# A change to a kernel

A Trainium2 kernel in raw Bass. Each change is traced through the code before it is run; then its result is given, and at the end why.

## The inputs

From the reference program:

~~~python
D_MODEL = 1024
BATCH = 1
SEQ = 2048
DEPTH = 1
DEC_BATCH = 8
DEC_SEQ = 8
PAST_LEN = 1024
PAGE_SIZE = 128
D_MIX = D_MODEL
H_M = 5
HD_M = 128
D_M = H_M * HD_M
H_A = 6
HD_A = 64
D_A = H_A * HD_A
CONV_W = 4
MLSTM_CHUNK = 64
DILATED_PATTERNS = ((128, 1), (512, 4), (2048, 16))
MAX_WINDOW = 2048
D_FF = ((8 * D_MODEL + 767) // 768) * 256
N_IN = 4 * D_M + 2 * H_M + 3 * D_A
EPS = 1e-6
kernel_name = "hymba_mlstm_dilated_swa_decoder_step"
_drawn_inputs = setup_inputs
def setup_inputs(seed: int = 0) -> dict:
    key = jax.random.key(seed)
    ks = jax.random.split(key, 24)
    f32 = jnp.float32
    wb = min(MAX_WINDOW, PAST_LEN)
    def nrm(k, shape, s=1.0):
        return s * jax.random.normal(k, shape, f32)
    return {
        "x_prompt": nrm(ks[0], (BATCH, SEQ, D_MODEL)),
        "x_sample": nrm(ks[1], (DEC_BATCH, DEC_SEQ, D_MODEL)),
        "cache_kv": nrm(ks[2], (DEPTH, DEC_BATCH, wb, 2, H_A, HD_A)),
        "state_C": nrm(ks[3], (DEPTH, DEC_BATCH, H_M, HD_M, HD_M), 0.05),
        "state_n": nrm(ks[4], (DEPTH, DEC_BATCH, H_M, HD_M), 0.1),
        "state_m": nrm(ks[5], (DEPTH, DEC_BATCH, H_M), 0.5),
        "state_conv": nrm(ks[6], (DEPTH, DEC_BATCH, CONV_W - 1, 2 * D_M)),
        "g_mix_pre": 1.0 + nrm(ks[7], (DEPTH, D_MODEL), 0.02),
        "g_mix_post": 1.0 + nrm(ks[8], (DEPTH, D_MODEL), 0.02),
        "g_ffn_pre": 1.0 + nrm(ks[9], (DEPTH, D_MODEL), 0.02),
        "g_ffn_post": 1.0 + nrm(ks[10], (DEPTH, D_MODEL), 0.02),
        "w_in": nrm(ks[11], (DEPTH, D_MODEL, N_IN), D_MODEL ** -0.5),
        "b_gates": jnp.concatenate(
            [nrm(ks[12], (DEPTH, H_M), 0.1),
             jnp.linspace(3.0, 6.0, H_M, dtype=f32)[None] + nrm(ks[13], (DEPTH, H_M), 0.1)], axis=-1),
        "w_conv": nrm(ks[14], (DEPTH, CONV_W, 2 * D_M), CONV_W ** -0.5),
        "g_mh": 1.0 + nrm(ks[15], (DEPTH, D_M), 0.02),
        "w_out": nrm(ks[16], (DEPTH, D_MIX, D_MODEL), D_MIX ** -0.5),
        "w_gate": nrm(ks[17], (DEPTH, D_MODEL, D_FF), D_MODEL ** -0.5),
        "w_up": nrm(ks[18], (DEPTH, D_MODEL, D_FF), D_MODEL ** -0.5),
        "w_down": nrm(ks[19], (DEPTH, D_FF, D_MODEL), D_FF ** -0.5),
    }
def setup_inputs(seed=0):
    import zlib
    import numpy as np
    out = dict(_drawn_inputs(seed))
    spreads = {}
    factors = {'g_mix_post': 3.604, 'g_ffn_pre': 3.429, 'g_ffn_post': 5.047, 'g_mh': 3.737}
    for name, (base, spread) in spreads.items():
        noise = np.random.default_rng([zlib.crc32(name.encode()), seed]).standard_normal(out[name].shape)
        drawn = base * np.exp(spread * noise) if base else spread * noise
        out[name] = __import__('jax').numpy.asarray(drawn.astype(out[name].dtype))
    for name, factor in factors.items():
        out[name] = (out[name] * factor).astype(out[name].dtype)
    return out
~~~

## The kernel

This version passes the check below. Parts that the changes do not touch are left out, as marked.

~~~python
from contextlib import ExitStack
import concourse.bass as bass
from concourse import mybir
F32 = mybir.dt.float32
BF16 = mybir.dt.bfloat16
ALU = mybir.AluOpType
ACT = mybir.ActivationFunctionType
ds = bass.ds
P = 128
D_MODEL = 1024
SEQ = 2048
DEC_BATCH = 8
DEC_SEQ = 8
PAST_LEN = 1024
H_M, HD_M = 5, 128
H_A, HD_A = 6, 64
D_M = H_M * HD_M
D_A = H_A * HD_A
CONV_W = 4
HIST = CONV_W - 1
# ... lines 21 to 24 left out
TILES = SEQ // P
SAMPLE_TILE = TILES
KT = D_MODEL // P
CHUNK = 512
CHUNKS = [(c * CHUNK, CHUNK) for c in range(SEQ // CHUNK)] + [(SEQ, NSAMP)]
NC = len(CHUNKS)
# ... lines 31 to 34 left out
PAIRS = H_A // 2
# ... lines 36 to 43 left out
CACHE_TILES = FAR_TILES + NEAR_TILES
KEYS = CACHE_TILES * P + DEC_SEQ
HT = H_A * DEC_SEQ
# ... lines 47 to 57 left out
class Sems:
    def __init__(self, nc):
        self._nc, self._taken = nc, []
    def new(self, *names):
        made = [self._nc.alloc_semaphore(name=n) for n in names]
        self._taken += made
        return made
# ... lines 65 to 79 left out
def product(pe, out, w_hi, w_lo, x_hi, x_lo, first, last, in_parts=False):
# ... lines 81 to 83 left out
DILATIONS = (1, 4, 16)
# ... lines 85 to 88 left out
VROW = 2 * 2 * (HD_A + 1)
def pattern_units():
    units = []
    for pair in range(PAIRS):
        for pat, dil in enumerate(DILATIONS):
# ... lines 94 to 102 left out
CLASSES = DILATIONS[2]
RUN = (P // CLASSES, P * DILATIONS[1] // CLASSES, P)
# ... lines 105 to 109 left out
def key_order(pat):
    run = RUN[pat]
    return [(n % run) * (P // run) + n // run for n in range(P)]
def query_tile(tokens, pat, r, b):
    dil = DILATIONS[pat]
    return tokens.rearrange("p (i r) -> p r i", r=dil)[:, r, b * P:(b + 1) * P]
def cached_rows(queue, g, tile, loaded, b, first):
    cols = slice(first, first + D_A)
    far = g.cache_kv[ds(b, 1), 0:FAR, cols].rearrange("o (f n r) c -> (o f) n r c", f=FAR_TILES, r=FAR_STRIDE)
    for f in range(FAR_TILES):
        queue.dma_start(tile[:, f, :], far[f, :, 0:DEC_SEQ, :]).then_inc(loaded, 16)
    near = g.cache_kv[ds(b, 1), FAR:, cols].rearrange("o (t p) c -> p (o t) c", p=P)
    queue.dma_start(tile[:, FAR_TILES:CACHE_TILES, :], near).then_inc(loaded, 16)
def stage_inputs_and_prompt_attention(nc, g, sems):
# ... lines 124 to 127 left out
    n_units = len(units)
    per_pair = n_units // PAIRS
    n_q, n_rows = NC, TILES + 1
    sequence_end = [max(u for u in range(n_units) if units[u][0:2] == (pair, pat)) + 1
# ... lines 132 to 138 stand in the diff
    stores_before = lambda slot, step: (step - slot + STAGES - 1) // STAGES
    with ExitStack() as ctx:
        sb = lambda n, s, d=F32, to=ctx: to.enter_context(nc.sbuf_tensor(n, s, d))
        pb = lambda n, w=CHUNK, to=ctx: to.enter_context(nc.psum_tensor(n, [P, w], F32))
        keys = g.a_keys[:, :].bitcast(BF16).rearrange("p (i q a n) -> p i q a n", i=2, q=PAIRS, a=2)
        k_hi, k_lo = keys[:, 0, :, :, :], keys[:, 1, :, :, :]
        raw_gates, raw_q, raw_kv = [g.a_w_raw[:, :, c0:c1] for c0, c1 in
                                    ((0, N_GATES), (N_GATES, N_GATES + D_A), (N_GATES + D_A, N_GATES + 3 * D_A))]
        q_area = [sb(f"a_x_then_q_st{i}", [P, NTOK]) for i in range(2)]
        q_st = [area[:, :].bitcast(BF16).rearrange("p (a n) -> p a n", a=2) for area in q_area]
        x = [q_area[i // 2][:, i % 2 * D_MODEL:(i % 2 + 1) * D_MODEL] for i in range(X_SLOTS)]
        gate_rows = [area[:, 2 * D_MODEL:] for area in q_area]
        xn_area = sb("a_xn_then_q_cls", [P, SEQ])
# ... lines 152 to 159 left out
        ps_q = [turned_then_q[:, i * CHUNK:(i + 1) * CHUNK] for i in range(2)]
        with ExitStack() as rows_scope:
# ... lines 162 to 164 left out
            kv = [sb(f"a_kv{i}", [P, 2 * D_A], to=rows_scope) for i in range(2)]
            vb = [g.a_vb[:, i * PAIRS * VROW:(i + 1) * PAIRS * VROW].rearrange("p (q i a c) -> p q i a c", q=PAIRS, i=2, a=2)
                  for i in range(2)]
            ps_k = [pb(f"a_ps_k{i}", to=rows_scope) for i in range(2)]
            ps_v = [pb(f"a_ps_v{i}", to=rows_scope) for i in range(2)]
            ps_kt = pb("a_ps_kt", 2 * CHUNK, rows_scope)
        v = [sb(f"a_v{i}", [P, TILES, VROW], BF16) for i in range(2)]
# ... lines 172 to 180 left out
        x_in = sems.new(*(f"a_x_in{i}" for i in range(X_SLOTS)))
        (gain_in, ident_in, gate_bias_in, pads_zeroed, power_ready, ss_ready, ms_ready, rstd_ready, xn_ready, turned_ready, hi_ready,
         turned_free, q_hi_split, q_split, gate_copied, gate_kept) = sems.new(
            "a_gain_in", "a_ident_in", "a_gate_bias_in", "a_pads_zeroed", "a_power_ready", "a_ss_ready", "a_ms_ready", "a_rstd_ready",
            "a_xn_ready", "a_turned_ready", "a_hi_ready", "a_turned_free", "a_q_hi_split", "a_q_split", "a_gate_copied", "a_gate_kept")
# ... lines 186 to 192 stand in the diff
         kv_done, k_turned, k_high, k_done, s_ready, s_done, exp_done, p_turned, p_high, p_done, pv_done, o_kept, q_sorted, low_kept) = sems.new(
# ... lines 194 to 219 stand in the diff
        with nc.Block() as block:
            @block.sync
            def _(sp):
                def load_x(t):
                    if t >= X_SLOTS:
                        sp.wait_ge(xn_ready, t - X_SLOTS + 1)
                    src = g.x_prompt[t * P:(t + 1) * P, :] if t < TILES else g.x_sample
                    sp.dma_start(x[t % X_SLOTS][0:rows_of(t), :], src).then_inc(x_in[t % X_SLOTS], 16)
# ... lines 228 to 244 left out
                for t in range(n_rows):
                    s, n = t % 2, rows_of(t)
                    if t + 6 < n_rows:
                        load_x(t + 6)
                    sp.wait_ge(rows_act, t + 1)
                    sp.wait_ge(kv_done, t + 1)
                    dst = g.kv_prompt[t * P:(t + 1) * P, :] if t < TILES else g.kv_sample
# ... lines 252 to 274 stand in the diff
                    sp.wait_ge(o_kept, 2 * step + 2)
                    sp.wait_ge(low_kept, 2 * step + 2)
                    rows = g.comb_dram[pat, :, pair * 2 * ROW:(pair + 1) * 2 * ROW]
                    rows = rows.rearrange("(b i r) c -> i b r c", i=P, r=dil)
                    dst = rows[:, 0, r0:r0 + n, :] if pat == 2 else rows[:, b0:b0 + n, r0, :]
                    src = stage[step % STAGES][:, 0:n, :, :].rearrange("p j a c -> p j (a c)")
                    sp.dma_start(dst, src).then_inc(store[step % STAGES], 16)
                    k = sequence_of(2 * step)
                    if k == len(sequence_end) - 1 and 2 * step == sequence_end[k - 1]:
                        sp.wait_ge(q_ready, PAIRS * n_q)
# ... lines 285 to 295 stand in the diff
            def _(pool):
                def sort_queries(pair, part):
                    if part == 0:
                        pool.wait_ge(q_done, (pair + 1) * n_q)
                        if pair:
                            pool.wait_ge(s_ready, pair * per_pair)
                    a, here = part // 4, slice(part % 4 * CLASSES // 4, (part % 4 + 1) * CLASSES // 4)
                    nc.gpsimd.tensor_copy(q_cls[:, a, :].rearrange("p (r i) -> p r i", r=CLASSES)[:, here, :],
                                          in_classes(q_st[pair % 2][:, a, 0:SEQ])[:, here, :]).then_inc(q_sorted, 1)
                def keep_low(u):
                    pair, pat, a, q_tiles = units[u]
                    step, n = u // 2, len(q_tiles)
                    if u % 2 == 0 and step >= STAGES:
                        pool.wait_ge(store[step % STAGES], step // STAGES * 16)
                    pool.wait_ge(s_done, u + 1)
                    nc.gpsimd.tensor_copy(stage[step % STAGES][:, 0:n, a, HD_A + 1], low[:, u % LOWS, 0:n]).then_inc(low_kept, 1)
# ... lines 312 to 324 left out
                    inverse_rms(t)
                for u in range(n_units):
                    keep_low(u)
# ... lines 328 to 339 stand in the diff
                    n = rows_of(t)
                    pe.wait_ge(xn_ready, t + 1)
                    if t:
# ... lines 343 to 346 left out
                def rows(t, ks=range(KT)):
# ... lines 348 to 353 left out
                    toks = slice(t * P, t * P + n)
                    for k in ks:
                        if t < 2:
                            pe.wait_ge(w_split, k + 1)
                        for out, cols in ((ps_k[s], slice(0, D_A)), (ps_v[s], slice(D_A, 2 * D_A + N_GATES))):
                            mm = product(nc.tensor, out[0:n, 0:cols.stop - cols.start], g.act_hi[:, k, toks], g.act_lo[:, k, toks],
# ... lines 360 to 377 left out
                def queries(pair, i, ks):
# ... lines 379 to 381 left out
                    if 0 in ks and nth >= 2:
                        pe.wait_ge(q_done, nth - 1)
                    cols = slice(pair * P, (pair + 1) * P)
# ... lines 385 to 389 left out
                def scores(u):
                    pair, pat, a, q_tiles = units[u]
                    if u % per_pair == 0:
                        pe.wait_ge(q_done, (pair + 1) * n_q if pair else 1)
                    if u == AHEAD:
                        pe.wait_ge(q_done, n_q)
# ... lines 396 to 400 left out
                    for r, b in q_tiles:
                        n = len(key_blocks(pat, r, b))
                        q = (q_cls[:, a, r * P:(r + 1) * P] if pat == 2 else
                             query_tile(q_st[pair % 2][:, a, 0:SEQ], pat, r, b))
                        for k, first in ((k_hi, True), (k_lo, False)):
                            mm = nc.tensor.matmul(ps_s[u % 2][:, at:at + n * P], q, key_run(k[:, pair, a, :], pat, r, b + 1 - n, n),
                                                  start=first, stop=not first)
                        at += n * P
                    mm.then_inc(s_ready, 1)
                def turn_probs(u):
                    pair, pat, a, q_tiles = units[u]
                    n = sum(len(key_blocks(pat, r, b)) for r, b in q_tiles)
# ... lines 413 to 418 left out
                    mm.then_inc(p_turned, 1)
                def weigh_values(u):
                    pair, pat, a, q_tiles = units[u]
# ... lines 422 to 429 stand in the diff
                    at = 0
                    for j, (r, b) in enumerate(q_tiles):
                        out = ps_o[u % 2][:, j * (HD_A + 1):(j + 1) * (HD_A + 1)]
                        blocks = key_blocks(pat, r, b)
                        for i, (kr, kb) in enumerate(blocks):
                            tile = v[k % 2][:, kb * DILATIONS[pat] + kr, :].rearrange("p (i a c) -> p i a c", i=2, a=2)
                            here = slice(at, at + P)
                            mm = product(nc.tensor, out, pt_hi[u % PT][:, here], pt_lo[u % PT][:, here], tile[:, 0, a, :],
                                         tile[:, 1, a, :], i == 0, i == len(blocks) - 1)
                            at += P
                    mm.then_inc(pv_done, 1)
# ... lines 441 to 477 left out
            def _(act):
# ... lines 479 to 502 left out
                def keep_rows(t):
# ... lines 504 to 510 left out
                    if t < TILES:
                        twice = ps_k[s][:, 0:D_A].rearrange("p (h d) -> p h d", h=H_A).unsqueeze(2).to_broadcast([P, H_A, 2, HD_A])
                        nc.scalar.activation(k_twice[s][:, :].rearrange("p (h i d) -> p h i d", h=H_A, i=2), twice,
                                             ACT.Copy).then_inc(rows_act, 1)
                    else:
                        nc.scalar.activation(kv[s][0:n, 0:D_A], ps_k[s][0:n, 0:D_A], ACT.Copy).then_inc(rows_act, 1)
                def keep_keys(t):
                    if t == 0:
# ... lines 519 to 534 stand in the diff
                    at = 0
                    for j, (r, b) in enumerate(q_tiles):
                        n = len(key_blocks(pat, r, b)) * P
                        here = probs[u % PROBS][:, at:at + n]
                        last = nc.scalar.activation(here, here, ACT.Exp, bias=low[:, u % LOWS, j:j + 1], scale=-1.0)
                        at += n
                    last.then_inc(exp_done, 1)
                def keep_probs(u):
                    pair, pat, a, q_tiles = units[u]
                    n = sum(len(key_blocks(pat, r, b)) for r, b in q_tiles) * P
                    act.wait_ge(p_turned, u + 1)
                    if u >= PT:
                        act.wait_ge(pv_done, u - PT + 1)
                    nc.scalar.activation(pt_hi[u % PT][:, 0:n], ps_t[u % 2][:, 0:n], ACT.Copy).then_inc(p_high, 1)
                def keep_output(u):
                    pair, pat, a, q_tiles = units[u]
                    n = len(q_tiles)
                    act.wait_ge(pv_done, u + 1)
# ... lines 553 to 557 left out
                def soften(part, step):
                    cols = SOFT_PARTS[part]
                    soft, f_rows = g.gates[SOFT_ROW:, cols], g.gates[F_GATE_ROW:GATE_ROWS, cols]
                    if step:
                        act.wait_ge(g.soft_done, part * 3 + step)
                    else:
                        act.wait_ge(gate_kept, -(-cols.stop // P))
# ... lines 565 to 598 left out
                keep_queries(0, 0)
                keep_gates(TILES)
                soften(1, 0)
                keep_queries(0, 1)
                soften(1, 1)
                keep_queries(0, 2)
# ... lines 605 to 607 left out
                for i in range(3, n_q):
                    keep_queries(0, i)
                keep_probs(0)
                for u in range(n_units):
                    if u + 2 < n_units:
                        exponentials(u + 2)
# ... lines 614 to 621 stand in the diff
                    nc.vector.memset(vb[s][:, :, 0, :, HD_A:], 1.0).then_inc(zeroed, 1)
                    nc.vector.memset(vb[s][:, :, 1, :, HD_A:], 0.0).then_inc(zeroed, 1)
                dve.wait_ge(zeroed, 4)
                def scale(t):
# ... lines 626 to 629 left out
                def keep_lower(t):
                    cols = slice(t * P, t * P + rows_of(t))
                    dve.wait_ge(hi_ready, t + 1)
                    nc.vector.tensor_tensor(g.act_lo[:, :, cols], turned[:, :, 0:rows_of(t)], g.act_hi[:, :, cols],
# ... lines 634 to 639 left out
                def split_q(half):
                    ks = slice(half * KT // 2, (half + 1) * KT // 2)
# ... lines 642 to 644 left out
                def keep_rows(t):
# ... lines 646 to 658 left out
                        return
                    nc.vector.tensor_copy(kv[s][0:n, D_A:], ps_v[s][0:n, 0:D_A]).then_inc(rows_dve, 1)
                    dve.wait_ge(rows_act, t + 1)
                    once = k_twice[s][:, :].rearrange("p (h i d) -> p h i d", h=H_A, i=2)[:, :, 0, :]
# ... lines 663 to 669 stand in the diff
                    nc.vector.tensor_tensor(vb[s][:, :, 1, :, 0:HD_A], rows, vb[s][:, :, 0, :, 0:HD_A], ALU.subtract).then_inc(v_done, 1)
                def keep_keys(t):
                    if t == TILES:
                        dve.wait_ge(k_turned, t + 1)
                        nc.vector.tensor_copy(g.k_new[:, :], ps_kt[:, 0:PAIRS * NSAMP]).then_inc(k_done, 1)
# ... lines 675 to 695 stand in the diff
                    if u == 0 or sequence_of(u - 1) != k:
                        dve.wait_ge(bias_in[k % 2], (k // 2 + 1) * 16)
                    if u >= LOWS:
                        dve.wait_ge(low_kept, u - LOWS + 1)
# ... lines 700 to 703 left out
                    for j, (r, b) in enumerate(q_tiles):
                        n = len(key_blocks(pat, r, b)) * P
                        off = BAND[pat] - n
                        last = nc.vector.tensor_tensor_reduce(
# ... lines 708 to 710 left out
                    last.then_inc(s_done, 1)
                def keep_probs(u):
                    pair, pat, a, q_tiles = units[u]
                    n = sum(len(key_blocks(pat, r, b)) for r, b in q_tiles) * P
                    dve.wait_ge(p_high, u + 1)
                    if u >= PT:
                        dve.wait_ge(pv_done, u - PT + 1)
# ... lines 718 to 727 left out
                for k in range(3, KT):
                    split(k)
                    if k == 6:
                        scale(2)
# ... lines 732 to 734 left out
                scale(3)
                keep_rows(0)
                for t in range(1, n_rows):
# ... lines 738 to 741 left out
                    if t + 3 < n_rows:
                        scale(t + 3)
                    if t + 3 == n_rows:
                        nc.vector.memset(g.q_pairs[:, :], 0.0)
                keep_keys(n_rows - 1)
                for i in range(3):
# ... lines 748 to 754 stand in the diff
                    keep_queries(0, i)
                mask_scores(2)
                keep_probs(0)
                for u in range(n_units):
                    if u + AHEAD < n_units:
# ... lines 760 to 767 stand in the diff
TAB_GAIN = TAB_CONV + 2 * CONV_W
TAB_HIST = TAB_GAIN + 1
TAB_N = TAB_HIST + 2 * DEC_BATCH * HIST
TAB = TAB_N + DEC_BATCH
K_SCALE = HD_M ** -0.5
ROW_W, ROW_E, ROW_M = 32, 64, 96
def stage_sample_and_gates(nc, g, sems):
    NEW = CACHE_TILES * P
    BIG = CHUNK // P
    with ExitStack() as ctx:
# ... lines 778 to 812 left out
        (k_in1, v_in0, v_in1, k_turned, big_hi, small_hi, big_done, small_done, q_high, ready, s_ready, s_done, exp_done,
         rden_done, p_done, p_turned, p_kept, o_ready, o_kept, o_turned, o_hi, o_lo) = sems.new(
# ... lines 815 to 817 left out
        (tab_in, carries_in, zeroed, gates_turned, tables_done, f_copied, lf_done, m_done, b_done, ends_done, decay_log,
         decay_exp, rows_exp, log_u_done, u_done, log_w_done, log_e_done, own_done, decay_ready, tok_ready, tok_done, out_dma) = sems.new(
# ... lines 820 to 822 left out
        k_in, v_in = [g.s_k_in0, k_in1], [v_in0, v_in1]
# ... lines 824 to 826 left out
        TOK_BANKS = [ps_big[0], ps_big[1], ps_small[1], ps_big[0], ps_big[1]]
# ... lines 828 to 832 left out
        with nc.Block() as block:
            @block.sync
            def _(sp):
                def keys(b):
                    cached_rows(sp, g, k_raw[b % 2], k_in[b % 2], b, 0)
                def values(b):
                    cached_rows(sp, g, v[b % 2], v_in[b % 2], b, D_A)
                    sp.dma_start(v[b % 2][0:DEC_SEQ, CACHE_TILES, :], g.kv_sample[ds(b * DEC_SEQ, DEC_SEQ), D_A:])\
                        .then_inc(v_in[b % 2], 16)
# ... lines 842 to 879 left out
            def _(pe):
# ... lines 881 to 909 left out
                def turn_k(b, slot, nth, pair):
# ... lines 911 to 915 left out
                    for tile in range(CACHE_TILES):
                        to = ps_big[bank] if tile < BIG else ps_small[bank]
# ... lines 918 to 941 left out
                def attend(b, slot, nth, more):
# ... lines 943 to 960 left out
                    for pair in range(PAIRS):
                        cols = slice(pair * P, (pair + 1) * P)
# ... lines 963 to 985 left out
            def _(act):
# ... lines 987 to 997 left out
                def token_row(at, src):
                    act.wait_ge(zeroed, 3)
                    scale = -1.0 if at == ROW_M else 1.0
                    nc.scalar.activation(stack[at:at + H_M, :], src, ACT.Exp, scale=scale).then_inc(rows_exp, 1)
                def attend(b, slot, nth, more):
                    act.wait_ge(p_turned, b + 1)
                    new = CACHE_TILES * HT
                    nc.scalar.activation(p_t[slot][:, 0:new], ps_p[:, 0:new], ACT.Copy)
                    nc.scalar.activation(p_t[slot][0:DEC_SEQ, new:], ps_p[0:DEC_SEQ, new:new + HT], ACT.Copy).then_inc(p_kept, 1)
# ... lines 1007 to 1031 left out
                for a in range(2):
                    rows = slice(a * HD_A, (a + 1) * HD_A)
                    out = ps_o[rows, 0:DEC_BATCH * HT].rearrange(by_head, q=PAIRS, a=2, t=DEC_SEQ)
                    for pair in range(PAIRS):
                        to = mix_a_hi[rows, pair * NSAMP:(pair + 1) * NSAMP].rearrange("p (b t) -> p b t", t=DEC_SEQ)
                        nc.scalar.activation(to, out[:, a, pair, :, :], ACT.Copy).then_inc(o_hi, 1)
            @block.vector
            def _(dve):
# ... lines 1040 to 1073 left out
                def keep_tables():
# ... lines 1075 to 1082 left out
                    for j in range(2):
                        at = TAB_HIST + j * DEC_BATCH * HIST
                        last = nc.vector.tensor_copy(tab[:, :, at:at + DEC_BATCH * HIST], hist[:, j, :, :])
                    last.then_inc(tables_done, 1)
# ... lines 1087 to 1096 left out
                def sample_maxima():
                    for s in range(DEC_BATCH):
                        here = slice(SEQ + s * DEC_SEQ, SEQ + (s + 1) * DEC_SEQ)
# ... lines 1100 to 1135 left out
                def keep_tokens(i):
# ... lines 1137 to 1139 left out
                    src = TOK_BANKS[i][0:n, 0:len(group) * P].rearrange("p (t q r) -> p r t q", t=len(group), q=TAB_SIZE)
                    dst = tab[0:n, :, group[0] * TAB_SIZE:(group[-1] + 1) * TAB_SIZE]
                    nc.vector.tensor_copy(dst.rearrange("p h (t q) -> p h t q", q=TAB_SIZE), src[:, 0:H_M, :, :]).then_inc(tok_done, 1)
# ... lines 1143 to 1180 left out
                for a in range(2):
                    rows = slice(a * HD_A, (a + 1) * HD_A)
                    out = ps_o[rows, 0:DEC_BATCH * HT].rearrange(by_head, q=PAIRS, a=2, t=DEC_SEQ)
                    for pair in range(PAIRS):
                        here = slice(pair * NSAMP, (pair + 1) * NSAMP)
# ... lines 1186 to 1189 left out
def pattern_rows(queue, g, tile, loaded, t):
    queue.dma_start(tile[:, :, :].rearrange("p (a h) c -> p a (h c)", a=len(DILATIONS)),
                    g.comb_dram[:, ds(t * P, P), :].rearrange("a p c -> p a c")).then_inc(loaded, 16)
def stage_mlstm(nc, g, sems):
# ... lines 1194 to 1197 left out
    with ExitStack() as ctx:
# ... lines 1199 to 1242 left out
        w_in = [g.m_w_in0, *sems.new("m_w_in1")]
        conv_dma = sems.new("m_conv_dma0", "m_conv_dma1")
        u_in, us_in, const_in, c_in, c_store, n_store, cp_store, np_store = sems.new(
            "m_u_in", "m_us_in", "m_const_in", "m_c_in", "m_c_store", "m_n_store", "m_cp_store", "m_np_store")
        g.last_stores = [(n_store, cp_store, np_store), (c_store,)]
        (w_hi_done, w_split, set_up, power_ready, hd_ready, u_ready, unit_ready, unit_kept, first_tap, taps_done, y_ready,
# ... lines 1249 to 1251 left out
         ml_done, fin_ready, fin_kept) = sems.new(
# ... lines 1253 to 1269 left out
        SAMPLE_COL = TILES * TAB_SIZE
# ... lines 1271 to 1277 left out
        with nc.Block() as block:
            @block.sync
            def _(sp):
# ... lines 1281 to 1288 left out
                for h in heads:
# ... lines 1290 to 1302 left out
                    for j in range(2):
                        sp.wait_ge(conv_kept, h * 2 + j + 1)
                        cols = slice(h * P + j * D_M, (h + 1) * P + j * D_M)
# ... lines 1306 to 1328 left out
            def _(pe):
# ... lines 1330 to 1370 left out
                def chunk(h, t):
                    s, here, base = t % 2, slice(t * P, (t + 1) * P), h * n_steps
# ... lines 1373 to 1470 left out
                def mix(tile, step, banks, with_high, with_low):
# ... lines 1472 to 1476 left out
                    for half, bank in enumerate(banks):
                        cols = slice(half * CHUNK, (half + 1) * CHUNK)
# ... lines 1479 to 1498 left out
            def _(act):
# ... lines 1500 to 1504 left out
                def keep_unit(h, i):
# ... lines 1506 to 1521 left out
                    nc.scalar.activation(y[i % 2][:, :], z[c % 2][:, 0:CHUNK], ACT.Copy,
                                         scale=hd[:, TAB_CONV + j * CONV_W:TAB_CONV + j * CONV_W + 1]).then_inc(first_tap, 1)
                def tanh_unit(h, i):
# ... lines 1525 to 1527 left out
                    nc.scalar.activation(th[i % 2][:, 0:n], y[i % 2][:, 0:n], ACT.Tanh,
                                         scale=1.0 if j == 0 else 1.0 / K_SCALE).then_inc(th_ready, 1)
# ... lines 1530 to 1534 left out
                def keep_rows(h, t):
                    act.wait_ge(rows_ready, h * n_all + t + 1)
                    if t < TILES:
                        after(act, hn_done, h * n_steps + max(t - V_SLOTS + 1, 0))
                        nc.scalar.activation(v1[:, t % V_SLOTS, 0:HD_M], rows_bank(h, t)[:, 0:P], ACT.Copy)
                        nc.scalar.activation(o_tanh[:, t % V_SLOTS, :], rows_bank(h, t)[:, P:2 * P], ACT.Tanh,
                                             scale=0.5).then_inc(rows_done, 1)
# ... lines 1542 to 1976 left out
PAIR = 2 * CHUNK
# ... lines 1978 to 1997 left out
    first = q * PAIR + second * CHUNK
    return x[:, HK:KT, first:first + CHUNK] if lower else x[:, 0:HK, first:first + CHUNK]
def stage_mix_out(nc, g, sems):
    HALVES = D_MODEL // CHUNK
    PAT = len(DILATIONS)
    AHEAD = 2
    STEPS = 9
    with ExitStack() as ctx:
# ... lines 2006 to 2044 left out
        with nc.Block() as block:
# ... lines 2046 to 2132 left out
            def _(act):
# ... lines 2134 to 2154 left out
                def step(t, s, n, nth, first, more):
# ... lines 2156 to 2176 left out
            def _(pool):
                nc.gpsimd.memset(power[:, :], -0.5).then_inc(power_ready, 1)
                pool.wait_ge(power_ready, 1)
                def step(t, s, n, nth, first, more):
# ... lines 2181 to 2189 left out
            def _(dve):
# ... lines 2191 to 2263 left out
                def step(t, s, n, nth, first, more):
# ... lines 2265 to 2284 left out
def stage_ffn(nc, g, sems):
    HALVES = D_MODEL // CHUNK
    NEAR, AWAY, SAMPLE = range(3)
# ... lines 2288 to 2298 left out
    with ExitStack() as ctx:
# ... lines 2300 to 2354 left out
        def h_all(h, i, rows):
            if rows == SAMPLE:
                return h[1][:, i * NSAMP:(i + 1) * NSAMP]
            first = i * PAIR + (CHUNK if rows == AWAY else 0)
            return h[0][:, first:first + CHUNK]
        def h_at(h, i, rows, n=0):
# ... lines 2361 to 2378 left out
        with nc.Block() as block:
            @block.sync
            def _(sp):
# ... lines 2382 to 2390 left out
                def load_x1(f):
# ... lines 2392 to 2394 left out
                    src = g.x1_dram[t * P:t * P + n, :]
# ... lines 2396 to 2426 left out
            def _(pe):
# ... lines 2428 to 2466 left out
                def unit(u):
# ... lines 2468 to 2471 left out
                    pe.wait_ge(kept, 3 * u + 1)
                    multiply(u, S2, one, False).then_inc(p_done, 1)
                    multiply(u, A12, bank2, True).then_inc(p_done, 1)
                    pe.wait_ge(kept, 3 * u + 3)
# ... lines 2476 to 2479 left out
                def down_tile(u, n, i):
# ... lines 2481 to 2483 left out
                    for half in range(HALVES):
                        cols = slice(half * CHUNK, (half + 1) * CHUNK)
# ... lines 2486 to 2488 left out
                def down_sample(u):
                    pe.wait_ge(h_done, row_at(u, SAMPLE))
                    for d in range(KT):
                        for i in range(PART):
                            cols = slice(d * P, (d + 1) * P)
# ... lines 2494 to 2496 left out
                def down(q, part):
                    u = q * HIDDEN_TILES + part * PART + PART - 1
                    first = down_at(q, part)
                    pe.wait_ge(down_low, u + 1)
                    if first:
                        pe.wait_ge(total_done, first)
# ... lines 2503 to 2508 left out
                    for n in range(2, PAIR_TILES):
# ... lines 2510 to 2513 left out
                        pe.wait_ge(total_done, first + n - 1)
# ... lines 2515 to 2517 left out
                    if q == 0:
                        pe.wait_ge(total_done, first + PAIR_TILES - 1)
# ... lines 2520 to 2533 left out
            def _(act):
# ... lines 2535 to 2566 left out
                def unit(u):
# ... lines 2568 to 2572 left out
                    nc.scalar.activation(near[v][:, :], bank1[v][:, :], ACT.Copy).then_inc(kept, 1)
# ... lines 2574 to 2579 left out
                    nc.scalar.activation(mid[v][:, :], bank3[:, :], ACT.Copy).then_inc(kept, 1)
# ... lines 2581 to 2589 left out
                    nc.scalar.activation(away[v][:, :], bank1[v][:, :], ACT.Copy).then_inc(kept, 1)
# ... lines 2591 to 2658 left out
            def _(dve):
# ... lines 2660 to 2712 left out
                def combine_near(u):
                    v = u % 2
                    dve.wait_ge(kept, 3 * u + 1)
                    dve.wait_ge(p_done, made(u, A12))
                    nc.vector.tensor_tensor(near[v][:, :], bank2[:, :], near[v][:, :], ALU.add).then_inc(combined, 1)
                def combine_mid(u):
                    v = u % 2
                    dve.wait_ge(kept, 3 * u + 2)
                    dve.wait_ge(p_done, made(u, S3))
                    nc.vector.tensor_tensor(mid[v][:, :], bank1[v][:, :], mid[v][:, :], ALU.add).then_inc(combined, 1)
                def combine_away(u):
                    v = u % 2
                    dve.wait_ge(kept, 3 * u + 3)
# ... lines 2726 to 2888 left out
def shape_constants():
# ... lines 2890 to 2898 left out
    for pat, dil in enumerate(DILATIONS):
# ... lines 2900 to 2914 left out
    chunk_of = np.concatenate([np.arange(SEQ) % P, a % DEC_SEQ]) != 0
# ... lines 2916 to 2923 left out
def build(nc, dram):
    with ExitStack() as ctx:
        sems = Sems(nc)
# ... lines 2927 to 2933 stand in the diff
        g.ident = sb(ctx, "ident", [P, P])
        act = sb(ctx, "act", [P, KT * NTOK])
        g.act_hi, g.act_lo = [act[:, i * KT * NTOK // 2:(i + 1) * KT * NTOK // 2].bitcast(BF16).rearrange("p (k n) -> p k n", k=KT)
# ... lines 2937 to 2939 left out
        with ExitStack() as kept, ExitStack() as mix:
            g.table = sb(kept, "table", [P, H_M, TAB])
            g.a_vb = g.m_w_raw0[:, :, :].rearrange("p k c -> p (k c)").bitcast(BF16)
            g.m_w_in0 = nc.alloc_semaphore(name="m_w_in0")
            g.k_new = sb(kept, "k_new_then_mix_s", [P, PAIRS * NSAMP])
            g.mix_s = [g.k_new[:, i * PAIRS * NSAMP // 2:(i + 1) * PAIRS * NSAMP // 2].bitcast(BF16) for i in range(2)]
            with ExitStack() as early:
                g.gates = sb(early, "gates", [SOFT_ROW + H_M, NTOK])
                g.soft_done = sems.new("g_soft_done")[0]
# ... lines 2949 to 2953 left out
                g.s_k_in0, g.s_bias_in = sems.new("s_k_in0", "s_bias_in")
                with ExitStack() as prompt:
                    g.a_keys = sb(prompt, "a_keys", [P, 2 * D_A * SEQ // P])
                    g.a_w_raw = g.a_keys[:, 0:KT * (2 * H_M + 3 * D_A)].rearrange("p (k c) -> p k c", k=KT)
                    g.a_w_in = sems.new(*(f"a_w_in{k}" for k in range(KT)))
                    stage_inputs_and_prompt_attention(nc, g, sems)
                stage_sample_and_gates(nc, g, sems)
                sems.give_back()
# ... lines 2962 to 2976 left out
            single0, single1, pair2, pair4 = sems.new("o_raw_in0", "o_raw_in1", "o_raw_in23", "o_raw_in45")
            g.o_raw_in = [(single0, 16), (single1, 16), (pair2, 32), (pair2, 32), (pair4, 32), (pair4, 32),
                          (single0, 32), (single1, 32)]
            g.o_w_hi_done, g.o_w_split, g.o_comb_in0, g.f_gate_in = sems.new("o_w_hi_done", "o_w_split", "o_comb_in0", "f_gate_in")
# ... lines 2981 to 2985 left out
            g.f_up_in, g.t_high, g.t_low, g.t_sums = sems.new("f_up_in", "f_t_high", "f_t_low", "f_t_sums")
            stage_mlstm(nc, g, sems)
            stage_mix_out(nc, g, sems)
            mix.close()
            stage_ffn(nc, g, sems)
# ... lines 2991 to 3007 left out
~~~

## The check

Each version is built for the chip and then run in the instruction-level simulator with its race detector on. The run must end, and the outputs must be finite and agree with the reference within bounds. A version can fail by a data race, a semaphore race, a deadlock, NaN or inf, wrong values, a read of memory that it has not written, or a refusal by the build. The simulator fills memory that was never written with NaN and refuses most reads of bytes that still belong to an earlier tile.

## Change 1, to the kernel above

~~~diff
--- before.py
+++ after.py
@@ -132,7 +132,8 @@
                     for pair in range(PAIRS) for pat in range(3)]
     sequence_of = lambda u: units[u][0] * 3 + units[u][1]
     rows_of = lambda t: P if t < TILES else NSAMP
-    value_loads = lambda k: sum(1 if i % 3 == 2 else CLASSES // 2 if i and i % 3 == 0 else CLASSES for i in range(k % 2, k + 1, 2))
+    value_loads = lambda k: sum(DILATIONS[1] if i % 3 == 1 else 1 for i in range(k % 2, k + 1, 2))
+    V_STORES = 1 + RUN[0]
     PT, PROBS, STAGES, AHEAD, LOWS, SORTS = 3, 3, 3, 3, 8, 8
     SOFT_AT = (13, 14, 15)
     SOFT_PARTS = (slice(0, 12 * P), slice(12 * P, NTOK))
@@ -186,7 +187,6 @@
         kv_store = sems.new("a_kv_store0", "a_kv_store1")
         v_store = sems.new("a_v_store0", "a_v_store1")
         v_in = sems.new("a_v_in0", "a_v_in1")
-        v_more, = sems.new("a_v_more")
         bias_in = sems.new("a_bias_in0", "a_bias_in1")
         store = sems.new(*(f"a_store{i}" for i in range(STAGES)))
         (w_hi_done, w_split, zeroed, q_ready, q_hi_done, q_done, rows_ready, rows_act, rows_dve, vh_done, v_done,
@@ -194,26 +194,38 @@
             "a_w_hi_done", "a_w_split", "a_zeroed", "a_q_ready", "a_q_hi_done", "a_q_done", "a_rows_ready",
             "a_rows_act", "a_rows_dve", "a_vh_done", "a_v_done", "a_kv_done", "a_k_turned", "a_k_high", "a_k_done", "a_s_ready",
             "a_s_done", "a_exp_done", "a_p_turned", "a_p_high", "a_p_done", "a_pv_done", "a_o_kept", "a_q_sorted", "a_low_kept")
+        def q_pieces(i):
+            n = CHUNKS[i][1]
+            return [(a, at, CHUNK // 2) for a in range(2) for at in (0, CHUNK // 2)] if n == CHUNK else [(a, 0, n) for a in range(2)]
+        def q_piece_at(pair, i, piece):
+            return sum(len(q_pieces(c)) for c in range(n_q)) * pair + sum(len(q_pieces(c)) for c in range(i)) + piece + 1
+        def q_kept_at(u):
+            pair, at = u // per_pair, u % per_pair
+            if pair == PAIRS - 1 or at < KT - 1:
+                return None
+            i, piece = (at - KT + 1) // KT, (at - KT + 1) % KT
+            if i == NC - 1:
+                return None
+            if i == NC - 2 and piece == len(q_pieces(i)):
+                return pair + 1, NC - 1, range(2)
+            return (pair + 1, i, [piece]) if piece < len(q_pieces(i)) else None
         def q_chunk_of(u):
             pair, at = u // per_pair, u % per_pair
             if pair == PAIRS - 1 or at > 4 * KT:
                 return None
             return (pair + 1, at // KT, at % KT) if at < 4 * KT else (pair + 1, NC - 1, None)
-        def load_values(queue, k, loaded, parts=range(CLASSES)):
+        def load_values(queue, k):
             pair, pat = k // 3, k % 3
-            rows, to = g.v_dram[:, pair * VROW:(pair + 1) * VROW], v[k % 2]
-            if pat == 2:
-                if 0 in parts:
-                    queue.dma_start(to[:, :, :], rows.rearrange("(i r) c -> i r c", r=CLASSES)).then_inc(loaded, 16)
-                return
-            by_a = rows.rearrange("(b i a r) c -> b a i r c", b=4, i=RUN[1], a=4)
-            by_r = rows.rearrange("(b i r) c -> r i b c", b=TILES, i=RUN[0])
-            for part in parts:
-                if pat == 1:
-                    b, a = part // 4, part % 4
-                    queue.dma_start(to[a * RUN[1]:(a + 1) * RUN[1], b * 4:(b + 1) * 4, :], by_a[b, a]).then_inc(loaded, 16)
-                else:
-                    queue.dma_start(to[part * RUN[0]:(part + 1) * RUN[0], :, :], by_r[part]).then_inc(loaded, 16)
+            to, loaded = v[k % 2], v_in[k % 2]
+            if pat == 0:
+                queue.dma_start(to[:, :, :], g.v_by_key[pair, :, :, :]).then_inc(loaded, 16)
+            elif pat == 1:
+                by_a = g.v_dram[pair, :, :].rearrange("(b i a r) c -> a i b (r c)", b=4, i=RUN[1], a=4)
+                for a in range(DILATIONS[1]):
+                    here = to[a * RUN[1]:(a + 1) * RUN[1], :, :].rearrange("p (b r) c -> p b (r c)", b=4)
+                    queue.dma_start(here, by_a[a]).then_inc(loaded, 16)
+            else:
+                queue.dma_start(to[:, :, :], g.v_dram[pair, :, :].rearrange("(i r) c -> i r c", r=CLASSES)).then_inc(loaded, 16)
         key_tile = lambda k, t: k.rearrange("p q a (r b i) -> p (q a) r b i", r=CLASSES, b=TILES)[:, :, :, t, :]
         turned_keys = ps_kt[:, 0:2 * D_A].rearrange("p (h i r) -> p h r i", h=H_A, r=CLASSES)
         turned_gates = ps_kt[0:GATE_ROWS, GATES_AT:GATES_AT + P]
@@ -252,23 +264,25 @@
                     sp.dma_start(dst, kv[s][0:n, :]).then_inc(kv_store[s], 16)
                     if t < TILES:
                         sp.wait_ge(v_done, t + 1)
-                        sp.dma_start(g.v_dram[t * P:(t + 1) * P, :], vb[s][:, :, :, :, :].rearrange("p q i a c -> p (q i a c)"))\
-                            .then_inc(v_store[s], 16)
+                        rows = vb[s][:, :, :, :, :].rearrange("p q i a c -> p q (i a c)")
+                        sp.dma_start(g.v_dram[:, t * P:(t + 1) * P, :].rearrange("q n c -> n q c"), rows).then_inc(v_store[s], 16)
+                        by_key = g.v_by_key[:, :, t, :].rearrange("q (r i) c -> i r q c", r=CLASSES)
+                        for i in range(RUN[0]):
+                            sp.dma_start(by_key[i], rows[i * CLASSES:(i + 1) * CLASSES, :, :]).then_inc(v_store[s], 16)
                 def penalties(k):
                     pair, pat = k // 3, k % 3
                     src = g.attn_bias[pair * 2:pair * 2 + 2, :, BAND_AT[pat]:BAND_AT[pat] + BAND[pat]].rearrange("h p c -> p h c")
                     sp.dma_start(bias[k % 2][:, :, 0:BAND[pat]], src).then_inc(bias_in[k % 2], 16)
                 for s in range(2):
-                    sp.wait_ge(v_store[s], TILES // 2 * 16)
+                    sp.wait_ge(v_store[s], TILES // 2 * V_STORES * 16)
                 sp.wait_ge(rows_ready, n_rows)
-                load_values(sp, 0, v_in[0], range(CLASSES // 2))
+                load_values(sp, 0)
                 for s in range(2):
                     sp.wait_ge(kv_store[s], (n_rows - s + 1) // 2 * 16)
                 sp.wait_ge(k_turned, n_rows)
                 penalties(0)
-                load_values(sp, 0, v_in[0], range(CLASSES // 2, CLASSES))
                 penalties(1)
-                load_values(sp, 1, v_in[1])
+                load_values(sp, 1)
                 for step in range(n_units // 2):
                     pair, pat, _, q_tiles = units[2 * step]
                     dil, (r0, b0), n = DILATIONS[pat], q_tiles[0], len(q_tiles)
@@ -285,11 +299,9 @@
                         cached_rows(sp, g, g.s_k_raw0, g.s_k_in0, 0, 0)
                         sp.dma_start(g.s_bias, g.sample_bias).then_inc(g.s_bias_in, 16)
                     if 1 <= k < len(sequence_end) - 1:
-                        nth, per_step = step - sequence_end[k - 1] // 2, CLASSES // 2 if pat == 2 else CLASSES // 4
-                        if nth == 0:
+                        if 2 * step == sequence_end[k - 1]:
                             penalties(k + 1)
-                        parts = range(nth * per_step, min((nth + 1) * per_step, CLASSES))
-                        load_values(sp, k + 1, v_in[(k + 1) % 2], parts[::2] if pat == 2 else parts)
+                            load_values(sp, k + 1)
                 for s in range(STAGES):
                     sp.wait_ge(store[s], stores_before(s, n_units // 2) * 16)
             @block.gpsimd
@@ -328,12 +340,6 @@
                     pair, at = u // per_pair, u % per_pair
                     if at < SORTS:
                         sort_queries(pair, at)
-                    k = sequence_of(u)
-                    nth = u - sequence_end[k - 1]
-                    if k % 3 == 2 and k + 1 < len(sequence_end) and AHEAD <= nth < AHEAD + 4:
-                        pool.wait_ge(pv_done, sequence_end[k - 1])
-                        first = (nth - AHEAD) * 4 + 1
-                        load_values(pool, k + 1, v_more, range(first, first + 4, 2))
             @block.tensor
             def _(pe):
                 def turn(t):
@@ -422,8 +428,6 @@
                     k = sequence_of(u)
                     if u == 0 or sequence_of(u - 1) != k:
                         pe.wait_ge(v_in[k % 2], value_loads(k) * 16)
-                        if k and k % 3 == 0:
-                            pe.wait_ge(v_more, k // 3 * CLASSES // 2 * 16)
                     pe.wait_ge(p_done, u + 1)
                     if u >= 2:
                         pe.wait_ge(o_kept, u - 1)
@@ -519,16 +523,17 @@
                         act.wait_ge(w_split, KT)
                         act.wait_ge(q_split, KT)
                     nc.scalar.activation(key_tile(k_hi, t), turned_keys, ACT.Copy).then_inc(k_high, 1)
-                def keep_queries(pair, i):
-                    nth, (c0, n) = pair * n_q + i, CHUNKS[i]
+                def keep_queries(pair, i, pieces=None):
+                    nth, c0 = pair * n_q + i, CHUNKS[i][0]
                     act.wait_ge(q_ready, nth + 1)
                     if pair >= 2 and i == 0:
                         act.wait_ge(s_ready, (pair - 1) * per_pair)
                         act.wait_ge(q_sorted, (pair - 1) * SORTS)
-                    for a in range(2):
-                        last = nc.scalar.activation(q_st[pair % 2][0:HD_A, a, c0:c0 + n],
-                                                    ps_q[nth % 2][a * HD_A:(a + 1) * HD_A, 0:n], ACT.Copy, scale=HD_A ** -0.5)
-                    last.then_inc(q_hi_done, 1)
+                    for piece in pieces or range(len(q_pieces(i))):
+                        a, at, n = q_pieces(i)[piece]
+                        nc.scalar.activation(q_st[pair % 2][0:HD_A, a, c0 + at:c0 + at + n],
+                                             ps_q[nth % 2][a * HD_A:(a + 1) * HD_A, at:at + n], ACT.Copy,
+                                             scale=HD_A ** -0.5).then_inc(q_hi_done, 1)
                 def exponentials(u):
                     pair, pat, a, q_tiles = units[u]
                     act.wait_ge(s_done, u + 1)
@@ -614,8 +619,8 @@
                     if u + 1 < n_units:
                         keep_probs(u + 1)
                     keep_output(u)
-                    if (chunk := q_chunk_of(u)) and chunk[2] in (KT - 1, None):
-                        keep_queries(chunk[0], chunk[1])
+                    if kept := q_kept_at(u):
+                        keep_queries(*kept)
             @block.vector
             def _(dve):
                 for s in range(2):
@@ -663,7 +668,7 @@
                     nc.vector.tensor_copy(kv[s][:, 0:D_A].rearrange("p (h d) -> p h d", h=H_A), once).then_inc(kv_done, 1)
                     dve.wait_ge(rows_dve, t + 1)
                     if t >= 2:
-                        dve.wait_ge(v_store[s], t // 2 * 16)
+                        dve.wait_ge(v_store[s], t // 2 * V_STORES * 16)
                     rows = kv[s][:, D_A:].rearrange("p (q a d) -> p q a d", q=PAIRS, a=2)
                     nc.vector.tensor_copy(vb[s][:, :, 0, :, 0:HD_A], rows).then_inc(vh_done, 1)
                     dve.wait_ge(vh_done, t + 1)
@@ -675,21 +680,23 @@
                         return
                     dve.wait_ge(k_high, t + 1)
                     nc.vector.tensor_tensor(key_tile(k_lo, t), turned_keys, key_tile(k_hi, t), ALU.subtract).then_inc(k_done, 1)
-                def keep_queries(pair, i):
-                    nth, (c0, n) = pair * n_q + i, CHUNKS[i]
-                    dve.wait_ge(q_hi_done, nth + 1)
-                    st = q_st[pair % 2]
-                    for a in range(2):
-                        src = ps_q[nth % 2][a * HD_A:(a + 1) * HD_A, 0:n]
-                        last = nc.vector.scalar_tensor_tensor(st[HD_A:P, a, c0:c0 + n], src, HD_A ** -0.5, st[0:HD_A, a, c0:c0 + n],
+                def keep_queries(pair, i, pieces=None):
+                    nth, c0 = pair * n_q + i, CHUNKS[i][0]
+                    st, all_pieces = q_st[pair % 2], q_pieces(i)
+                    for piece in pieces or range(len(all_pieces)):
+                        a, at, n = all_pieces[piece]
+                        src, cols = ps_q[nth % 2][a * HD_A:(a + 1) * HD_A, at:at + n], slice(c0 + at, c0 + at + n)
+                        dve.wait_ge(q_hi_done, q_piece_at(pair, i, piece))
+                        last = nc.vector.scalar_tensor_tensor(st[HD_A:P, a, cols], src, HD_A ** -0.5, st[0:HD_A, a, cols],
                                                               ALU.mult, ALU.subtract)
-                        if n < CHUNK:
+                        if i == NC - 1:
                             at = pair * (DEC_BATCH * HT + 2 * DEC_SEQ)
                             own = g.q_pairs[a * HD_A:(a + 1) * HD_A, at:at + DEC_BATCH * HT]
                             own = own.rearrange("p (b c) -> p b c", b=DEC_BATCH)[:, :, a * DEC_SEQ:(a + 1) * DEC_SEQ]
                             last = nc.vector.tensor_scalar(own, src.rearrange("p (b t) -> p b t", b=DEC_BATCH), HD_A ** -0.5, None,
                                                            ALU.mult)
-                    last.then_inc(q_done, 1)
+                        if piece == len(all_pieces) - 1:
+                            last.then_inc(q_done, 1)
                 def mask_scores(u):
                     pair, pat, a, q_tiles = units[u]
                     k = sequence_of(u)
@@ -748,7 +755,7 @@
                     keep_queries(0, i)
                 for s in range(2):
                     dve.wait_ge(kv_store[s], (n_rows - s + 1) // 2 * 16)
-                    dve.wait_ge(v_store[s], TILES // 2 * 16)
+                    dve.wait_ge(v_store[s], TILES // 2 * V_STORES * 16)
                 mask_scores(0)
                 mask_scores(1)
                 for i in range(3, n_q):
@@ -760,8 +767,8 @@
                         mask_scores(u + AHEAD)
                     if u + 1 < n_units:
                         keep_probs(u + 1)
-                    if (chunk := q_chunk_of(u)) and chunk[2] in (KT - 1, None):
-                        keep_queries(chunk[0], chunk[1])
+                    if kept := q_kept_at(u):
+                        keep_queries(*kept)
 TAB_LOG, TAB_SIZE = 0, 4
 TAB_DECAY = (TILES + 1) * TAB_SIZE
 TAB_CONV = TAB_DECAY + SEGMENTS
@@ -2927,7 +2934,8 @@
         g = Program(dram)
         internal = lambda name, shape, d=F32: nc.dram_tensor(name, shape, d, kind="Internal").ap()
         g.u_dram = internal("u_rows", (H_M, NTOK))
-        g.v_dram = internal("v_rows", (SEQ, PAIRS * VROW), BF16)
+        g.v_dram = internal("v_rows", (PAIRS, SEQ, VROW), BF16)
+        g.v_by_key = internal("v_by_key", (PAIRS, P, TILES, VROW), BF16)
         g.comb_dram = internal("pattern_rows", (len(DILATIONS), SEQ, H_A * ROW))
         g.x1_dram = internal("x1_rows", (NTOK, D_MODEL))
         sb = lambda scope, n, s, d=F32: scope.enter_context(nc.sbuf_tensor(n, s, d))
~~~

### Trace

1. The diff in order.
 - `value_loads` is recounted, and `V_STORES = 1 + RUN[0]` is new.
 - `v_more` is removed.
 - `q_pieces`, `q_piece_at` and `q_kept_at` are new.
 - `load_values` is rewritten over `g.v_dram` and the new `g.v_by_key`, into `v[k % 2]`.
 - The sync engine stores each value tile nine times and loads each sequence whole.
 - The Pool loads go, and so does the PE wait on `v_more`.
 - ACT and DVE `keep_queries` work in pieces of `ps_q`, counted by `q_hi_done` and `q_done`.
 - DVE waits on `v_store` are rescaled.
 - The DRAM tensors are reshaped.

2. Store counts. `RUN[0]` = 128/16 = 8, so `V_STORES` = 9: one store to `v_dram` and eight to `v_by_key`, each adding 16. Slot s holds 8 tiles, so its final value is 8*9*16 = 1152, which `TILES // 2 * V_STORES * 16` equals. Reuse of `vb[s]` at t=2 waits 144, at t=9 waits 576, at t=15 waits 1008. Tile t's stores are issued only after `v_done` t+1, which follows that wait, so later increments cannot fill an earlier count. This meets the Trainium skill's warning, on its DMA page, about two DMAs in flight sharing one semaphore.

3. Is the key order right? `by_key` splits n as `(r i)` with r=16, i=8, so row n = 8r+i. `rows[i*16:(i+1)*16]` gives token 16i+r. `key_order(0)` maps n to (n%8)*16 + n//8 = 16i+r. For n=9: r=1, i=1, token 17, and the DMA puts partition 17 in row 9. The column t is the block, as in the old `by_r`. Shapes are [16, 3, 260] on both sides, and partitions step only in dim 0.

4. Pattern 1: token = 512b+16i+4a+r. The source is [32, 4, 1040] and the destination is partitions 32a..32a+31 viewed as [32, 4, 1040]. `r` and `c` merge because rows are 260 apart, and the tile index is 4b+r as before. Pattern 2 keeps `(i r) c`, now from one pair's contiguous plane. All of `v_dram` is written by 16 tiles before either use, and `v_by_key` takes 16 tiles x 8 x 16 rows, so every row is written.

5. Load counts. `v_in[0]` serves k=0,2,4,6,8 with 1,1,4,1,1 loads; `v_in[1]` serves k=1,3,5,7 with 4,1,1,4. `value_loads(4)` = 6 and `value_loads(7)` = 10, and both agree. The removed PE wait on `v_more` went with loads that no longer exist.

6. Can a whole load overwrite live values? Load k+1 is issued when `2 * step == sequence_end[k - 1]`, after `o_kept` reaches `2 * step + 2`. That implies the values of sequence k-1, whose buffer is reused, have been multiplied. For k=1 this loads k=2 into `v[0]` after sequence 0. The Pool's `pv_done` wait guarded only its own loads. Reading the DRAM tensors needs only the `v_store` waits, which precede load 0.

7. Load 0 now covers partitions 64 to 127 before the `kv_store` and `k_turned` waits. Does `v[0]` lie over `kv`? The old code already wrote partitions 0 to 63, all columns of `v[0]`, at the same place, and the `kv` stores read every partition, the lower half included. An overlap there would already have collided in the passing version. Load 1 stays after both waits.

8. Query pieces. Full chunks have four pieces of 256 columns and the last has two of 64, so 18 per pair. `q_piece_at(0,0,0)`=1, `(0,4,1)`=18, `(1,0,0)`=19, `(2,4,1)`=54. ACT increments once per piece in the same order, so DVE reads a written high half. `q_done` rises once per chunk, on the last piece; DVE is strict FIFO, and its last wait also covers all ACT reads. PE reuse of `ps_q` through `q_done` stays sound. The inner `at =` is overwritten by the next piece, after `cols` and `src` were formed.

9. Does `q_kept_at` reach the last chunk? at=7..10 keeps chunk 0, 15..18 chunk 1, 23..26 chunk 2, 31..34 chunk 3, and 35 the 64-column chunk. This needs at least 36 units per pair. Score banks are 512 wide, so a unit holds at most four 128-key blocks. Patterns 0 and 1 take about 8 units per head and pattern 2 takes 4, so a pair has about 40. The unit builder's body is left out; this count fits the old loads' step arithmetic.

10. Deadlock? PE starts chunk 2 at at=16 and needs chunk 0, finished at 10. Chunk 4 at 32 needs chunk 2, finished at 26. The next pair's chunk 0 needs chunk 3, finished at 34. Scores for the next pair, three units ahead, are wanted near at=37, after 35. Piece 35 rests on outputs and probabilities that PE supplies before then. `sort_queries` waits on the same finished count.

11. One overlap is new. ACT's old increment came after both reads of the `ps_q` bank. Now DVE may read piece 0 (a=0, columns 0 to 255) while ACT reads piece 1 (a=0, columns 256 to 511): same bank, same partitions. Nothing orders that DVE read against the next ACT read: `keep_queries(0, 0)` issues the four ACT pieces together. The Trainium skill's PSUM page says two engines on one bank and quadrant collide, reads against reads included. Against a memory-value race, both are reads with disjoint bytes and disjoint SBUF outputs (partitions 0 to 63 versus 64 to 127). The final ACT loop of the sample stage also increments `o_hi` after every read of `ps_o`, which hints at the same overlap in the passing kernel, but the DVE wait there is left out. Whether the detector counts read against read is not settled by the printed lines.

12. Weighing. Layouts, counts, buffer reuse and the piece schedule close. The riskiest new access is the DVE read of a `ps_q` piece beside ACT's next read; its data is ordered by `dve.wait_ge(q_hi_done, q_piece_at(pair, i, piece))`, yet the bank is not exclusive. If that counts, a PSUM bank conflict comes first; otherwise nothing fails. The forecast leans to a pass, with that reservation.

Verdict before the run: it passes the check (chance of passing: 64 in 100).

### Result

The version failed with a data race.

~~~text
PsumBankConflict: PSUM bank conflict (core 0): DVE READ(a_turned_then_q) and the earlier Activation READ(a_turned_then_q) both use PSUM bank 0, partitions 0-31, and nothing orders them: the earlier instruction is Activation instruction #106 and engine DVE is only synchronized with Activation instructions through #105.
Prior Instruction I-5758 : ACT Activation out=[dt.bfloat16@a_x_then_q_st0_set+256:[[4224, 64], [1, 256]]] in=[dt.float32@a_turned_then_q_set+256:[[1024, 64], [1, 256]], 0, 0.125, 0] func=ActivationFunctionType.Copy  update:S[a_q_hi_done]++1
Current Instruction I-7260 : DVE TensorScalarPtr wait:S[a_q_hi_done]>=1 out=[dt.bfloat16@a_x_then_q_st0_set+270336:[[4224, 64], [1, 256]]] in=[dt.float32@a_turned_then_q_set:[[1024, 64], [1, 256]], 0.125, dt.bfloat16@a_x_then_q_st0_set:[[4224, 64], [1, 256]]] op0=AluOpType.mult reverse0=False op1=AluOpType.subtract reverse1=False apply_transpose=False is_tensor_scalar_addr=False is_scalar_tensor_tensor=True is_tensor_tensor_scan=False negate_second_output=False 
~~~

## Trying a fix

Step 11 found it: I-7260 reads DVE piece 0 after `a_q_hi_done` 1, while I-5758, Activation #106, reads piece 1 at column 256 of PSUM bank 0, partitions 0-31. DVE knows Activation only through #105. Its wait must count both ACT pieces of the same `a`.

~~~diff
--- before.py
+++ after.py
@@ -687,5 +687,5 @@
                         a, at, n = all_pieces[piece]
                         src, cols = ps_q[nth % 2][a * HD_A:(a + 1) * HD_A, at:at + n], slice(c0 + at, c0 + at + n)
-                        dve.wait_ge(q_hi_done, q_piece_at(pair, i, piece))
+                        dve.wait_ge(q_hi_done, q_piece_at(pair, i, (a + 1) * len(all_pieces) // 2 - 1))
                         last = nc.vector.scalar_tensor_tensor(st[HD_A:P, a, cols], src, HD_A ** -0.5, st[0:HD_A, a, cols],
                                                               ALU.mult, ALU.subtract)
~~~

Full chunks now wait for piece 1 or 3, the last chunk for 0 or 1. ACT's other `a` lies in different quadrants. The new risk is deadlock: DVE at unit 7 waits for ACT at unit 8, whose `exponentials(10)` needs `mask_scores(10)` and whose output needs DVE `keep_probs(8)`, both already issued. Left-out PE waits and a hidden fault keep some doubt, but a pass is likely. Chance of passing: 82 in 100.

The patched version passed the check.

The pass confirms that waiting for both ACT pieces of one `a` orders the PSUM reads, and that the unit schedule did not deadlock; the patched version was not run on a chip. The patch cures the fault. It gives up the overlap of DVE's first column half with ACT's second half of the same `a`, and keeps the overlap across the two values of `a`. The forecast says itself that left-out PE waits were a doubt.

## Why change 1 failed

The deciding rule is in the Trainium skill's PSUM page: ScalarE and VectorE reads of one bank and quadrant collide, even at disjoint columns, and colliding readers mostly get wrong data. On a chip the values read can therefore be wrong whenever the two overlap in time. Before the change the single `last.then_inc(q_hi_done, 1)` stood on the last ACT read of the chunk, so DVE could not start beside an ACT read of that chunk.

The trace in hindsight. Step 11 found the exact pair and quoted the rule, then dropped it: "Whether the detector counts read against read is not settled by the printed lines." The page it had just cited counts reads against reads as collisions, seen on 20 of 20 executes. With that rule, a wait for 1 against ACT's second increment was enough to forecast the failure. Arguing from "both are reads with disjoint bytes" answered the wrong question, since the rule goes by bank and quadrant.

The appeal to `o_hi` was also empty. Each activation there carries its own increment and the matching DVE wait is not printed, so it said nothing of an overlap in the passing kernel.

Step 12 then ranked the fault as a reservation and forecast a pass. The wait orders the written half in SBUF, but it does not protect the DVE read of the bank from ACT's next read. The counts in steps 2, 5 and 8 stand on recount.

To carry over. When one completion increment over several PSUM reads is split per piece, check that each access of the other engine is ordered, before or after, with every read of that bank and quadrant, not only with the read of the bytes it consumes; two reads by different engines count as a conflict.
